# A change to a kernel

A Trainium2 kernel in raw Bass. Each change is traced through the code before it is run; then its result is given, and at the end why.

## The inputs

From the reference program:

~~~python
D_MODEL = 1024
BATCH = 1
SEQ = 128
DEPTH = 2
DEC_BATCH = 1
DEC_SEQ = 256
PAST_LEN = 128
GRID_W = 64
D_CONV = 512
CONV_K = 31
N_HEADS = 8
QK_NOPE = 64
QK_ROPE = 32
QK_DIM = QK_NOPE + QK_ROPE
V_DIM = 64
Q_LORA = 256
KV_LORA = 128
N_GROUPS = 4
EXPERTS_PER_GROUP = 4
N_EXPERTS = N_GROUPS * EXPERTS_PER_GROUP
TOP_K_IN_GROUP = 2
D_EXPERT = 256
ROPE_BASE = 10000.0
Q_BLOCK = 128
EPS = 1e-6
IN_W = 2 * D_CONV + Q_LORA + KV_LORA + QK_ROPE + 2 * D_MODEL
kernel_name = 'hybrid_conv_mla_hmoe_diffusion_step'
~~~

The reference program's inputs, by name, type and shape:

~~~text
x_prompt: float32 [1, 128, 1024]
x_sample: float32 [1, 256, 1024]
cache_ckv: float32 [1, 2, 128, 128]
cache_krope: float32 [1, 2, 128, 32]
c: float32 [1, 1024]
c_ctx: float32 [1024]
w_ada: float32 [2, 1024, 6144]
b_ada: float32 [2, 6144]
norm1: float32 [2, 1024]
w_in: float32 [2, 1024, 3488]
q_lora_norm: float32 [2, 256]
w_uq: float32 [2, 256, 768]
kv_lora_norm: float32 [2, 128]
w_ukv: float32 [2, 128, 1024]
q_norm: float32 [2, 96]
k_norm: float32 [2, 96]
w_o: float32 [2, 512, 1024]
conv_dw: float32 [2, 31, 512]
conv_dw_b: float32 [2, 512]
conv_ln_g: float32 [2, 512]
conv_ln_b: float32 [2, 512]
w_pw2: float32 [2, 512, 1024]
w_out: float32 [2, 1024, 1024]
norm2: float32 [2, 1024]
w_group: float32 [2, 1024, 4]
b_group: float32 [2, 4]
w_expert: float32 [2, 1024, 16]
b_expert: float32 [2, 16]
w1: float32 [2, 16, 1024, 256]
w3: float32 [2, 16, 1024, 256]
w2: float32 [2, 16, 256, 1024]
~~~

## The kernel

This version passes the check below. Parts that the changes do not touch are left out, as marked.

~~~python
from contextlib import ExitStack
import numpy as np
import concourse.bass as bass
from concourse import mybir
F32 = mybir.dt.float32
I32 = mybir.dt.int32
F32R = mybir.dt.float32r
ALU = mybir.AluOpType
ACT = mybir.ActivationFunctionType
AX_X = mybir.AxisListType.X
P = 128
LAYERS = 2
D = 1024
KD = D // P
CTX, LAT, PAST = 128, 256, 128
TOK = CTX + LAT
TT = TOK // P
KEYS = TOK + PAST
KT = KEYS // P
GRID_W = 64
DC = 512
KC = DC // P
TAPS = 31
HALF = TAPS // 2
# ... lines 25 to 28 left out
LAT_W = QL + KVL + ROPE
SMALL = 328
GROUPS, EPG = 4, 4
EXPERTS = GROUPS * EPG
FE = 256
EPS = 1e-6
U_CTX = HALF
U_LAT = HALF + CTX + HALF
U_W = U_LAT + LAT + HALF
Z_W = U_W - 2 * HALF
Z_LAT = CTX + HALF
UNIT = 2048
SLOTS = 6
ADA_UNITS = 6 * D * KD // UNIT
ADA_FIRST = 2 * D * KD // UNIT
# ... lines 44 to 47 left out
def pre_stream():
# ... lines 49 to 53 left out
    for c in range(KD):
        out += [("gate", c), ("ada", next(ada))]
    nxt = iter(range(ADA_FIRST))
    for name in ("wo", "pw2"):
        for c in range(2):
            out += [(name, c), ("next", next(nxt))]
    for c in range(4):
        out.append(("wout", c))
        if c < 4 - NEXT_LAST:
            out.append(("next", next(nxt)))
    return out + [("next", n) for n in nxt]
# ... lines 65 to 67 left out
GROUP_UNITS = 3 * EPG
SPLIT = [e for e in PRE if e[0] in ("lat", "glu", "gate", "wo", "pw2", "wout")]
# ... lines 70 to 73 left out
def place_of(n):
    if SPLIT_AT[("gate", 0)] <= n < EARLY_SPLITS:
        return (n - SPLIT_AT[("gate", 0)]) % 2
# ... lines 77 to 80 left out
_FIELDS = [("b_ada", 48), ("norm1", KD), ("norm2", KD), ("dw", KC * TAPS), ("dw_b", KC), ("ln_g", KC),
           ("ln_b", KC), ("q_lora", QL // P), ("kv_lora", 1), ("q_norm", QK), ("k_norm", QK),
           ("route_b", GROUPS + EXPERTS), ("route_w", KD * (GROUPS + EXPERTS)),
# ... lines 84 to 89 left out
NR = GROUPS + EXPERTS
C_ID, C_ONE, C_TRI, C_SLOT, C_SEL, C_ROPE, C_ORD, C_ADA = 0, 128, 256, 384, 512, 514, 514 + 64, 514 + 68
NCONST = C_ADA + 16
CONV_TMP = 2 * KD - 3
CONV_GLU = [0, 8, 8, 10]
CONV_GATES = [12, 6, 6, 6, 6, 6, 6, 9]
# ... lines 96 to 106 stand in the diff
    while n < PRE_UNITS and PRE[n][0] in ("ada", "next"):
        out.append(PRE[n])
        n += 1
    return out
LATT_AFTER = 2
def pre_jobs():
    jobs = []
    def add(name, index, taker, bank=None):
        if bank is None:
            bank = add.next
            add.next = (add.next + 1) % add.banks
        jobs.append((name, index, bank, taker))
# ... lines 119 to 132 left out
    for c in range(KC):
# ... lines 134 to 145 left out
    for c in range(KD):
        add("gate", 2 * c, "act")
        add("gate", 2 * c + 1, "act")
# ... lines 149 to 185 left out
JOBS = pre_jobs()
# ... lines 187 to 189 left out
TAKEN = {}
# ... lines 191 to 196 left out
def build(nc, wfirst, wpre, wmoe, x0, cond, par_in, const_in, x_out, ckv_out, kr_out):
    ctx = ExitStack()
    with ctx:
# ... lines 200 to 205 left out
        def place(name, n, dt=F32, at=None):
            assert name not in names
            names.add(name)
            if at is None:
                at = region(n)
            return nc.alloc_sbuf_tensor_at(name, [P, n], dt, offset=at)[:, :]
# ... lines 212 to 215 left out
        def v3(a, c):
            return a.rearrange("p (c n) -> p c n", c=c)
# ... lines 218 to 232 left out
        rounds, before = counts[0:1, 0:LAYERS], counts[0:1, LAYERS:2 * LAYERS + 1]
# ... lines 234 to 237 left out
        gates_at = region(2 * KD * TOK)
        gates = v3(place("gates", 2 * KD * TOK, at=gates_at), 2 * KD)
        h = gates[:, 0:KD, :]
        conv_tmp = v3(place("conv_tmp", 2 * Z_W, at=gates_at + 4 * CONV_TMP * TOK), 2)
        conv_at = region(KC * (U_W + Z_W) + 8)
        u = v3(place("u", KC * U_W, at=conv_at), KC)
        z = v3(place("z", KC * Z_W, at=up32(conv_at + 4 * KC * U_W)), KC)
        cT_hi = v3(place("cT_hi", KC * TOK, F32R, at=conv_at), KC)
# ... lines 246 to 251 left out
        o_at = q_at + 4 * UNIT
        o = v3(place("o", TT * DC, at=o_at), TT)
        cT_lo = v3(place("cT_lo", KC * TOK, F32R, at=o_at + 4 * TT * DC), KC)
        assert o_at + 4 * (TT * DC + KC * TOK) <= k_at + 4 * KT * H * QK
        places_at = region(4 * UNIT)
        qT = v3(place("qT", H * TOK, at=places_at), H)
        kT = v3(place("kT", H * KEYS, at=places_at + 4 * H * TOK), H)
        w_hi = [place(f"w_hi{n}", UNIT, F32R, at=places_at + 4 * 2 * UNIT * n) for n in range(2)]
        w_lo = [place(f"w_lo{n}", UNIT, F32R, at=places_at + 4 * (2 * n + 1) * UNIT) for n in range(2)]
        w_hi.append(place("w_hi2", UNIT, F32R, at=v_at))
        w_lo.append(place("w_lo2", UNIT, F32R, at=q_at))
        w_hi.append(place("w_hi3", UNIT, F32R, at=o_at))
        w_lo.append(place("w_lo3", UNIT, F32R, at=conv_at))
        work_at = region(3 * TOK + 2 * TOK + KEYS + 1024)
        probs = v3(place("probs", 3 * TOK, at=work_at), 3)
        cq = v3(place("cq", TT * QL, at=work_at), TT)
        ckv = v3(place("ckv", TT * KVL, at=work_at + 4 * TT * QL), TT)
        probsT_at = work_at + 4 * 3 * TOK
        probsT = v3(place("probsT", 2 * TOK, at=probsT_at), 2)
        cqT = v3(place("cqT", 2 * TOK, at=probsT_at), 2)
        ckvT_at = probsT_at + 4 * 2 * TOK
        ckvT = place("ckvT", KEYS, at=ckvT_at)
        scratch_at = ckvT_at + 4 * KEYS
        scratch = v3(place("scratch", 1024, at=scratch_at), 2)
# ... lines 276 to 291 stand in the diff
        def sm(n):
            at[0] += n
            return small[:, at[0] - n:at[0]]
        lat_ss = sm(6)
        kr_ss = sm(KT)
        lat_r = sm(6)
        head_r = sm(56)
        row_max = head_r[:, 0:H * TT]
        row_sum = head_r[:, H * TT:2 * H * TT]
        head_ss = sm(TT * NR)
        lg = v3(head_ss, TT)
        best = sm(TT)
        tie = v3(sm(TT * 4), TT)
        low = sm(TT)
        oh_g = v3(sm(TT * 4), TT)
        oh_sum = v3(sm(TT * 4), TT)
        oh_1 = v3(sm(TT * 4), TT)
        oh_2 = v3(sm(TT * 4), TT)
        ex = v3(sm(TT * 5), TT)
        e_own = v3(sm(TT * 4), TT)
        e_rest = v3(sm(TT * 4), TT)
        m1 = sm(TT)
        m2 = sm(TT)
        gw = sm(TT)
        dn = sm(TT)
        v1 = sm(TT)
        v2 = sm(TT)
        cw = v3(sm(TT * 4), TT)
# ... lines 320 to 326 stand in the diff
        ident = const[:, C_ID:C_ID + P]
        ones = const[:, C_ONE:C_ONE + P]
        tri = const[:, C_TRI:C_TRI + P]
        slot_no = const[:, C_SLOT:C_SLOT + P]
        sel = const[:, C_SEL:C_SEL + 2]
# ... lines 332 to 337 left out
        dw = pf("dw").rearrange("p (c n) -> p c n", c=KC)
        def slot(s, n=1):
            return ring[:, s * UNIT:(s + n) * UNIT]
# ... lines 341 to 366 left out
        hg_hi_done = sem("hg_hi_done")
# ... lines 368 to 395 left out
        pick_ready = sem("pick_ready")
        pickT_full = sem("pickT_full")
        pickT_taken = sem("pickT_taken")
        hg_full = sem("hg_full")
        hg_dve = sem("hg_dve")
# ... lines 401 to 437 left out
        def make_hi(eng, base, use16, n):
# ... lines 439 to 443 left out
            nc.scalar.activation(w_hi[place_of(n)], slot(pre_slot(at)), ACT.Copy).then_inc(split_hi, 1)
# ... lines 445 to 448 left out
        def lower(out, whole, leading):
            return nc.vector.tensor_tensor(out, whole, leading.bitcast(F32), ALU.subtract)
# ... lines 451 to 504 left out
        def _(pool):
            pool.dma_start(par, par_in[0]).then_inc(par_loaded, 16)
            with pool.Fori(0, LAYERS) as l:
# ... lines 508 to 514 left out
                for tap in range(1, TAPS):
                    if tap > 2:
                        pool.wait_ge(pool_order, 2 * tap - 3)
                    nc.gpsimd.tensor_scalar(conv_tmp[:, tap % 2, :], u[:, 0, tap:tap + Z_W], dw[:, 0, tap:tap + 1], None,
                                            ALU.mult).then_inc(pool_order, 1)
# ... lines 520 to 531 left out
        def _(pe):
# ... lines 533 to 538 left out
            def transposes(out, srcs):
                for n, src in enumerate(srcs):
                    m = nc.tensor.transpose(out[:, n * P:(n + 1) * P], src, ident)
                    if n == 0 and len(srcs) > 1:
                        first(m)
                return m
            def product(out, lhs, rhs):
                n = len(lhs)
                for i in range(n):
                    m = mm(out, lhs[i], rhs[i], start=(i == 0), stop=(i == n - 1))
                    if i == 0 and n > 1:
                        first(m)
                return m
# ... lines 552 to 578 left out
            for n in range(ADA_FIRST + 1):
                if n < ADA_FIRST:
# ... lines 581 to 583 left out
                    ada_rows_of(slot(n % SLOTS), ps[:, n % 2, :]).then_inc(ada_full, 1)
                if n:
# ... lines 586 to 589 left out
                    ada_columns(ps[:, 2 + n % 2, :], (n - 1) % 2).then_inc(adaT_full, 1)
            assert not held
            with pe.Fori(0, LAYERS) as l:
# ... lines 593 to 597 left out
                def begin(name, index=0, source=None):
                    j = JOB[(name, index)]
                    bank = JOBS[j][2]
                    earlier = [(n, i) for n, i, b, _ in JOBS[:j] if b == bank][-1:] + ([source] if source else [])
                    last = {TAKEN[e][0]: e for e in sorted(earlier, key=lambda e: TAKEN[e][1])}
# ... lines 603 to 617 left out
                def ada(entry):
                    if stage:
                        last = stage.pop()
                        out = begin("adaT", last)
                        wait_taken(pe, l, "ada", last)
                        ada_columns(out, JOB_ADA[last] % 2).then_inc(psum_full, 1)
# ... lines 624 to 692 left out
                product(out[:, 0:Z_W], [ones] * KC, [z[:, c, :] for c in range(KC)]).then_inc(psum_full, 1)
# ... lines 694 to 704 left out
                def scores(i):
# ... lines 706 to 709 left out
                    product(out[:, 0:n], [qT[0:QK, hd, t * P:(t + 1) * P]], [keys]).then_inc(psum_full, 1)
# ... lines 711 to 729 left out
                last = None
                for i in range(H * TT + 2):
                    if i < H * TT:
                        scores(i)
                    if i >= 2:
# ... lines 735 to 737 left out
                        last = turned
# ... lines 739 to 755 left out
                widen("pw2", 2, pairs(cT_hi, cT_lo, KC, 0, TOK), lambda i: pe.wait_ge(conv_act, l + 1) if i == 0 else None)
# ... lines 757 to 771 left out
                n = TT * GROUPS
                mm(out[:, 0:n], tri, oh_g.rearrange("p t g -> p (t g)"), start=True, stop=False)
                mm(out[:, GROUPS:n], ones, oh_sum[:, 0:TT - 1, :].rearrange("p t g -> p (t g)"), start=False, stop=True)
                mm(out[:, n:n + GROUPS], ones, oh_sum[:, TT - 1, :], start=True, stop=True).then_inc(psum_full, 1)
                for j in range(2 * TT):
                    t, half = divmod(j, 2)
                    out = begin("hrow", j)
                    transposes(out, [h[:, half * 4 + b, t * P:(t + 1) * P] for b in range(4)]).then_inc(psum_full, 1)
                assert not held
                pe.wait_ge(routed, l + 1)
# ... lines 782 to 793 stand in the diff
                                       start=(t + part == 0), stop=(t == TT - 1 and part == 1))
# ... lines 795 to 816 stand in the diff
                        held.append(split_used)
                    def turn(e):
                        pe.wait_ge(hm_ready, i * EPG + (e + 1))
                        if e < 2:
                            pe.wait_ge(pickT_taken, i + 1)
                        else:
                            pe.wait_ge(hT_taken, i * EPG + (e - 1))
                        transposes(ps[:, 6 + e % 2, :], [hm[:, e % 2, b * P:(b + 1) * P] for b in range(2)]
                                   ).then_inc(hT_full, 1)
                    def down(e):
                        m = GROUP_AT[("down", e, 0)]
                        wait_made(pe, mbase, m)
                        pe.wait_ge(hT_taken, i * EPG + (e + 1))
                        hi, lo = v3(w_hi[m % MOE_PLACES], 2), v3(w_lo[m % MOE_PLACES], 2)
                        for half in range(2):
                            a, b = half * 512, (half + 1) * 512
                            m = split_product(
                                ps[:, half, :], [(hT_hi[:, e % 2, c, :], hT_lo[:, e % 2, c, :]) for c in range(2)],
                                [(hi[:, c, a:b], lo[:, c, a:b]) for c in range(2)], start=(e == 0), stop=(e == EPG - 1))
                        m.then_inc(w2_done, 1)
                        held.append(split_used)
# ... lines 838 to 862 stand in the diff
                        mm(ps[:, bank, 0:TOK], y_lo[:, c * P:(c + 1) * P], pickT, start=False, stop=True
                           ).then_inc(back_full, 1)
                    assert not held
                with pe.Fori(0, n) as p:
                    i0 = pe.snap(done + p * GROUPS)
# ... lines 868 to 876 stand in the diff
            count = [0]
            def chain(ins):
                count[0] += 1
                ins.then_inc(act_order, 1)
                act.wait_ge(act_order, count[0])
# ... lines 882 to 886 left out
            af(cond_sb[:, :, :], cond_sb[:, :, :], ACT.Silu).then_inc(cond_ready, 1)
            act.wait_ge(set_up, 1)
            with act.Fori(0, LAYERS) as l:
# ... lines 890 to 895 left out
                def norm(which):
                    for c in range(KD):
# ... lines 898 to 901 left out
                        af(h[:, c, :], x[:, c, :], ACT.Square).then_inc(sq_ready, 1)
# ... lines 903 to 905 left out
                    af(rs[:, 0:TOK], ps_of("ss", which)[:, 0:TOK], ACT.Sqrt, bias=eps[:, 0:1],
                       scale=1.0 / D).then_inc(taken["act"], 1)
# ... lines 908 to 910 left out
                    for c in range(KD):
                        act.wait_ge(xn_ready, l * 2 * KD + (which * KD + c + 1))
                        out, done_sem = (h, h_raw) if which else (h_hi, h_hi_done)
                        for st, (a, b) in enumerate(((0, CTX), (CTX, TOK))):
                            m = af(out[:, c, a:b], h[:, c, a:b], ACT.Identity, bias=mod[:, 24 * which + c, st:st + 1],
# ... lines 916 to 927 left out
                af(lat_r[:, 3:6], lat_ss[:, 3:6], ACT.Sqrt, bias=eps[:, 0:1], scale=1.0 / KVL).then_inc(lat_rms, 1)
                hi(3)
                hi(4)
                for c in range(KC):
# ... lines 932 to 934 left out
                    af(sig[:, c % 2, :], ps_of("glu_b", c)[:, 0:TOK], ACT.Sigmoid).then_inc(taken["act"], 1)
# ... lines 936 to 938 left out
                for j in range(2 * TT):
# ... lines 940 to 943 left out
                    elif n_sq == 0:
                        wait_taken(act, l, "glu_a", KC - 1)
                    src = ps_of("q", j)[:, 0:H * QK // 2]
                    af(scratch[:, n_sq % 2, 0:H * QK // 2], src, ACT.Square).then_inc(squared, 1)
# ... lines 948 to 950 left out
                for t in range(KT):
# ... lines 952 to 954 left out
                    af(scratch[:, n_sq % 2, :], src, ACT.Square).then_inc(squared, 1)
                    af(k[:, t, :, 0:NOPE], src.rearrange("p (h d) -> p h d", h=H), ACT.Copy).then_inc(taken["act"], 1)
                    n_sq += 1
                    wait_full(act, l, "v", t)
                    af(v[:, t, :], ps_of("v", t), ACT.Copy).then_inc(taken["act"], 1)
                act.wait_ge(head_summed, l + 1)
                af(head_r[:, 0:24], head_ss[:, 0:24], ACT.Sqrt, bias=eps[:, 1:2], scale=1.0)
                af(head_r[:, 24:56], head_ss[:, 24:56], ACT.Sqrt, bias=eps[:, 0:1], scale=1.0 / QK).then_inc(head_rooted, 1)
                for c in range(2 * KD):
                    wait_full(act, l, "gate", c)
                    if c == CONV_TMP:
                        act.wait_ge(conv_pool_done, l + 1)
                    af(gates[:, c, :], ps_of("gate", c)[:, 0:TOK], ACT.Sigmoid).then_inc(taken["act"], 1)
                    if c % 2 and 8 + c // 2 < EARLY_SPLITS:
                        hi(8 + c // 2)
                for hd in range(H):
                    wait_full(act, l, "qT", hd)
                    af(qT[0:QK, hd, :], ps_of("qT", hd)[0:QK, 0:TOK], ACT.Copy).then_inc(taken["act"], 1)
                    if hd == 3:
                        wait_taken(act, l, "mean")
                        af(u[:, :, HALF:HALF + Z_W], z[:, :, :], ACT.Square).then_inc(z_squared, 1)
                wait_full(act, l, "var")
                af(rs[:, :], ps_of("var")[:, 0:Z_W], ACT.Sqrt, bias=eps[:, 0:1], scale=1.0 / DC).then_inc(taken["act"], 1)
                for hd in range(H):
                    wait_full(act, l, "kT", hd)
                    af(kT[0:QK, hd, :], ps_of("kT", hd)[0:QK, :], ACT.Copy).then_inc(taken["act"], 1)
# ... lines 981 to 988 left out
                def copy_pT(i):
# ... lines 990 to 992 left out
                    af(probsT[:, i % 2, 0:n], ps_of("pT", i)[:, 0:n], ACT.Copy).then_inc(taken["act"], 1)
# ... lines 994 to 1000 left out
                for c in range(4):
                    wait_full(act, l, "oT", c)
                    af(oT_hi[:, c, :], ps_of("oT", c)[:, 0:TOK], ACT.Copy).then_inc(oT_hi_done, 1)
# ... lines 1004 to 1006 left out
                for c in range(KC):
                    m = af(z[:, c, :], z[:, c, :], ACT.Silu, scale=pf("ln_g")[:, c:c + 1], bias=pf("ln_b")[:, c:c + 1])
                chain(m)
                for c in range(KC):
                    af(cT_hi[:, c, 0:CTX], z[:, c, 0:CTX], ACT.Copy)
                    af(cT_hi[:, c, CTX:TOK], z[:, c, Z_LAT:Z_W], ACT.Copy).then_inc(cT_hi_done, 1)
                hi(EARLY_SPLITS + 3)
                hi(EARLY_SPLITS + 4)
                for c in range(KD):
                    act.wait_ge(sum_raw, l * KD + (c + 1))
                    af(h_hi[:, c, :], gates[:, c, :], ACT.Copy).then_inc(sum_hi_done, 1)
# ... lines 1018 to 1022 left out
                for j in range(2 * TT):
                    t, half = divmod(j, 2)
                    if j == 0:
                        act.wait_ge(ex_in, l + 1)
                        af(ex, ex, ACT.Exp).then_inc(ex_out, 1)
                    wait_full(act, l, "hrow", j)
                    af(hrow_hi[:, t, half * 512:(half + 1) * 512], ps_of("hrow", j), ACT.Copy).then_inc(hrow_hi_done, 1)
                act.wait_ge(routed, l + 1)
                n = passes(act, l)
# ... lines 1032 to 1040 stand in the diff
                    def hi(m):
                        act.wait_ge(w_landed[pre_slot(m)], m16 + turns_in(m))
# ... lines 1043 to 1049 stand in the diff
                        act.wait_ge(pickT_full, i + 1)
                        af(pickT, ps[:, 6, 0:TOK], ACT.Copy).then_inc(pickT_taken, 1)
                    def silu(e):
                        act.wait_ge(hid_full, i * EPG + (e + 1))
                        if e >= 2:
                            act.wait_ge(hm_ready, i * EPG + (e - 1))
                        af(hs[:, e % 2, :], ps[:, 2 + e % 2, 0:FE], ACT.Silu).then_inc(silu_done, 1)
                    def hT(e):
                        act.wait_ge(hT_full, i * EPG + (e + 1))
                        if e >= 2:
                            act.wait_ge(w2_done, i * EPG + (e - 1))
                        af(hT_hi[:, e % 2, :, :], v3(ps[:, 6 + e % 2, 0:FE], 2), ACT.Copy).then_inc(hT_hi_done, 1)
# ... lines 1062 to 1083 stand in the diff
            vs = nc.vector.tensor_scalar
            stt = nc.vector.scalar_tensor_tensor
            copy = nc.vector.tensor_copy
            count = [0]
            def mark(ins):
# ... lines 1089 to 1104 left out
            copy(condp[:, :, 0:2], cond_sb[:, :, :]).then_inc(condp_ready, 1)
# ... lines 1106 to 1108 left out
            for n in range(ADA_FIRST + 1):
                if n < ADA_FIRST:
# ... lines 1111 to 1113 left out
                    copy(ada_rows[:, n % 2, :], ps[:, n % 2, 0:ADA_COLS]).then_inc(ada_taken, 1)
                if n:
                    dve.wait_ge(adaT_full, n)
                    add_bias(mod_next[:, 2 * n - 2:2 * n, :], ps[:, 2 + n % 2, 0:4],
# ... lines 1118 to 1121 left out
            with dve.Fori(0, LAYERS) as l:
# ... lines 1123 to 1142 left out
                def ada(entry):
                    if stage:
                        kind, n = last = stage.pop()
                        wait_full(dve, l, "adaT", last)
# ... lines 1147 to 1149 left out
                        add_bias(out, ps_of("adaT", last)[:, 0:4], pf("b_ada")[:, b0:b0 + 2]).then_inc(taken["dve"], 1)
                    if entry is not None:
# ... lines 1152 to 1155 left out
                        copy(ada_rows[:, order % 2, :], ps_of("ada", entry)[:, 0:ADA_COLS]).then_inc(taken["dve"], 1)
# ... lines 1157 to 1190 left out
                for t in range(TT):
# ... lines 1192 to 1194 left out
                    copy(kr[:, t, :], src[:, QL + KVL:QL + KVL + ROPE]).then_inc(taken["dve"], 1)
# ... lines 1196 to 1219 left out
                for c in range(KC):
# ... lines 1221 to 1228 left out
                    if c == LATT_AFTER:
                        mark(copy(ckvT[:, TOK:KEYS], pf("cache_ckv")))
                        for n in range(3):
# ... lines 1232 to 1234 left out
                            vs(dst, ps_of("latT", n)[:, 0:TOK], part, None, ALU.mult).then_inc(taken["dve"], 1)
# ... lines 1236 to 1321 left out
                def copy_pT(i):
# ... lines 1323 to 1326 left out
                    copy(probsT[:, i % 2, 0:n], ps_of("pT", i)[:, 0:n]).then_inc(taken["dve"], 1)
# ... lines 1328 to 1334 left out
                for t in range(TT):
                    vt(o[:, t, :].rearrange("p (h d) -> p h d", h=H), ps[:, 5 + t, :].rearrange("p (h d) -> p h d", h=H),
                       bc_head(row_sum[:, t * H:(t + 1) * H], VD), ALU.mult).then_inc(taken["dve"], 1)
                lo(EARLY_SPLITS)
                dve.wait_ge(ckv_stored, l * 32 + 32)
                for c in range(4):
                    dve.wait_ge(oT_hi_done, l * 4 + (c + 1))
                    lower(oT_lo[:, c, :], ps_of("oT", c)[:, 0:TOK], oT_hi[:, c, :]).then_inc(taken["dve"], 1)
                lo(EARLY_SPLITS + 1)
                lo(EARLY_SPLITS + 2)
                for c in range(KC):
                    dve.wait_ge(cT_hi_done, l * KC + (c + 1))
# ... lines 1347 to 1358 left out
                def finish_sum(c):
                    dve.wait_ge(sum_hi_done, l * KD + (c + 1))
                    lower(h_lo[:, c, :], gates[:, c, :], h_hi[:, c, :]).then_inc(merged, 1)
                for c in range(KD):
                    wait_full(dve, l, "pw2", c)
                    vt(gates[:, c, :], gates[:, c, :], ps_of("pw2", c)[:, 0:TOK], ALU.mult).then_inc(taken["dve"], 1)
# ... lines 1365 to 1412 left out
                vt(oh_sum[:, 2, :], oh_sum[:, 1, :], oh_g[:, 2, :], ALU.add).then_inc(onehot_ready, 1)
                vt(ex[:, :, 0:4], g_lg, b4(best), ALU.subtract)
                for t in range(TT):
                    own = tmp16[:, t * 16:(t + 1) * 16].rearrange("p (e g) -> p e g", e=EPG)
                    mark(vt(own, lg[:, t, GROUPS:NR].rearrange("p (g e) -> p e g", g=GROUPS),
                            oh_g[:, t, :].unsqueeze(1).broadcast_to([P, EPG, GROUPS]), ALU.mult))
                dve.wait_ge(dve_order, count[0])
                chain(nc.vector.tensor_reduce(e_own.rearrange("p t e -> p (t e)"),
                                              tmp16.rearrange("p (n g) -> p n g", g=GROUPS), AX_X, ALU.add))
                chain(nc.vector.tensor_reduce(m1, e_own, AX_X, ALU.max))
                chain(one_hot(oh_1, e_own, m1))
                chain(stt(e_rest, oh_1, -3.0e38, e_own, ALU.mult, ALU.add))
# ... lines 1425 to 1429 left out
                chain(vt(tie, rank[:, 0:TT, :], oh_g, ALU.mult))
                chain(nc.vector.tensor_reduce(pos, tie, AX_X, ALU.add))
                nc.vector.tensor_reduce(most[:, 0:1], rank[:, TT, :], AX_X, ALU.max).then_inc(taken["dve"], 1)
                wait_taken(dve, l, "rank")
                chain(vs(most[:, 1:2], most[:, 0:1], float(P), 1.0, ALU.is_gt, ALU.add))
                chain(vs(most[:, 2:3], most[:, 0:1], float(2 * P), None, ALU.is_gt))
                chain(vt(most[:, 1:2], most[:, 1:2], most[:, 2:3], ALU.add))
                mark(copy(rounds[0:1, bass.ts(l, 1)], most[0:1, 1:2]))
                chain(copy(low[0:1, 0:1], before[0:1, bass.ts(l, 1)]))
                chain(stt(low[0:1, 1:2], most[0:1, 1:2], float(GROUPS), low[0:1, 0:1], ALU.mult, ALU.add))
                copy(before[0:1, bass.ds(l + 1, 1)], low[0:1, 1:2]).then_inc(routed, 1)
                dve.wait_ge(ex_out, l + 1)
                mark(nc.vector.tensor_reduce(gw, ex[:, :, 0:4], AX_X, ALU.add))
                chain(vs(dn, ex[:, :, 4], 1.0, None, ALU.add))
                chain(vt(dn, dn, gw, ALU.mult))
                chain(nc.vector.reciprocal(v1, dn))
                chain(vt(v2, v1, ex[:, :, 4], ALU.mult))
                mark(vt(cw, oh_1, b4(v1), ALU.mult))
                chain(vt(cw2, oh_2, b4(v2), ALU.mult))
                chain(vt(cw, cw, cw2, ALU.add))
                for j in range(2 * TT):
                    t, half = divmod(j, 2)
                    dve.wait_ge(hrow_hi_done, l * 2 * TT + (j + 1))
                    a, b = half * 512, (half + 1) * 512
                    lower(hrow_lo[:, t, a:b], ps_of("hrow", j), hrow_hi[:, t, a:b]).then_inc(taken["dve"], 1)
                dve.wait_ge(routed, l + 1)
# ... lines 1456 to 1506 stand in the diff
                        dve.wait_ge(back_full, i * KD + (c + 1))
                        for st, (a, b) in enumerate(((0, CTX), (CTX, TOK))):
                            m = stt(x[:, c, a:b], ps[:, bank, a:b], mod[:, 40 + c, st:st + 1], x[:, c, a:b],
                                    ALU.mult, ALU.add)
                        m.then_inc(x_moe, 1)
                    dve.wait_ge(x_moe, i * KD + 2 * KD)
                with dve.Fori(0, n) as p:
                    i0 = dve.snap(done + p * GROUPS)
                    make_pick(0)
                    lo = make_lo_of(i0)
                    lo(0)
# ... lines 1518 to 1527 stand in the diff
    kk, n = w.shape
    return w.reshape(kk // P, P, n // cols, cols).transpose(2, 1, 0, 3).reshape(n // cols, P, kk // P * cols)
def _unit(a):
    out = np.zeros((P, UNIT), np.float32)
    out[:, :a.shape[1]] = a
    return out[None]
def _pre_units(w, l):
    w_in = w["w_in"][l]
    i0, i3 = 2 * DC, 2 * DC + LAT_W
    glu = w_in[:, :i0].reshape(D, 2, KC, P).transpose(0, 2, 1, 3).reshape(D, i0)
    latent = _fold(w_in[:, i0:i3], LAT_W).reshape(P, 2, 4 * LAT_W)
    ukv = w["w_ukv"][l].reshape(KVL, H, NOPE + VD)
    ukv = np.concatenate([ukv[:, :, :NOPE].reshape(KVL, -1), ukv[:, :, NOPE:].reshape(KVL, -1)], axis=1)
    by = {"lat": np.concatenate([_unit(latent[:, n]) for n in range(2)]), "glu": _fold(glu, 256),
          "gate": _fold(w_in[:, i3:], 256), "uq": _unit(_fold(w["w_uq"][l], H * QK)[0]), "ukv": _unit(ukv),
          "pw2": _fold(w["w_pw2"][l], 512), "wo": _fold(w["w_o"][l], 512), "wout": _fold(w["w_out"][l], 256),
          "ada": _fold(w["w_ada"][l], ADA_COLS), "next": _fold(w["w_ada"][(l + 1) % LAYERS], ADA_COLS)}
    return np.stack([by[kind][n] for kind, n in PRE])
def _moe_units(w, l):
    w13 = np.concatenate([w["w1"][l], w["w3"][l]], axis=2)
    up = w13.reshape(EXPERTS, 2, 4, P, 2 * FE).transpose(0, 1, 3, 2, 4).reshape(EXPERTS, 2, P, UNIT)
    down = w["w2"][l].reshape(EXPERTS, 2, P, D).transpose(0, 2, 1, 3).reshape(EXPERTS, P, UNIT)
    return np.stack([np.stack([up[g * EPG + e, half] if kind == "up" else down[g * EPG + e] for kind, e, half in GROUP])
                     for g in range(GROUPS)])
def _columns(a):
    return a.reshape(-1, P).T
def _params(w, l):
    row = lambda a: np.broadcast_to(a.reshape(1, -1), (P, a.size))
    route = np.concatenate([w["w_group"][l], w["w_expert"][l]], axis=1)
    parts = {
        "b_ada": np.concatenate([_columns(w["b_ada"][l])[:, 16:], _columns(w["b_ada"][(l + 1) % LAYERS])[:, :16]], axis=1),
        "norm1": _columns(w["norm1"][l]), "norm2": _columns(w["norm2"][l]),
        "dw": w["conv_dw"][l].reshape(TAPS, KC, P).transpose(2, 1, 0).reshape(P, -1),
# ... lines 1561 to 1605 left out
~~~

## The check

Each version is built for the chip and then run in the instruction-level simulator with its race detector on. The run must end, and the outputs must be finite and agree with the reference within bounds. A version can fail by a data race, a semaphore race, a deadlock, NaN or inf, wrong values, a read of memory that it has not written, or a refusal by the build. The simulator fills memory that was never written with NaN and refuses most reads of bytes that still belong to an earlier tile. The race detector takes semaphore waits and drains, with what follows from them, as order. Queue order serves between TensorE's matmuls and transposes, except in the row-tile case below; on another engine it does not order a compute instruction's write after an earlier compute instruction's read, whatever the distance. It also counts as data races, when nothing orders them, two engines on one PSUM bank and 32-partition quadrant, reads included; two matmuls from different row tiles of one tiling mode into one bank and quadrant; and two Pool instructions in which different Q7 cores both read or both write the same 16 partitions, the cores being counted from each operand's start partition. A wait on an engine's compute instruction covers its earlier compute instructions. Most reads of SBUF or PSUM bytes last written under another tensor's name are refused, padding included.

## Change 1, to the kernel above

~~~diff
--- before.py
+++ after.py
@@ -96,11 +96,18 @@
 EXPERT_STEPS = [("split", 3), ("split", 4), ("places", 0), ("gate", 0), ("split", 5), ("turn", 0), ("split", 6),
                 ("gate", 1), ("split", 7), ("split", 8), ("turn", 1), ("split", 9), ("gate", 2), ("split", 10),
                 ("turn", 2), ("split", 11), ("gate", 3), ("split", 12), ("turn", 3), ("split", 13), ("gather", 0),
-                ("split", 14), ("sum", 0), ("sum", 1), ("gather", 1)]
-BACK_BANKS = (6, 4, 0, 1, 7, 5, 6, 4)
-def group_steps(last):
+                ("gather", 1), ("split", 14), ("sum", 0), ("sum", 1), ("weights", 0), ("gather", 2), ("gather", 3)]
+BACK_BANKS = (6, 0, 7, 1, 4, 5, 6, 0)
+PAIR = 2
+QUARTERS = 4
+STEPS_TO = {("quarter", 0): 1, ("quarter", 1): 2, ("weights", 0): 3, ("weights", 1): 4, ("quarter", 2): 5,
+            ("quarter", 3): 6}
+def gathers_next(g):
+    return g % PAIR == PAIR - 1 and g < GROUPS - 1
+def group_steps(g):
     return [(kind, n) for kind, n in EXPERT_STEPS
-            if not (last and (kind == "gather" or kind == "split" and n >= GROUP_UNITS))]
+            if not (kind in ("weights", "gather") and not gathers_next(g)
+                    or kind == "split" and n >= GROUP_UNITS and g == GROUPS - 1)]
 def adas_after(kind, c):
     n = PRE_AT[(kind, c)] + 1
     out = []
@@ -276,16 +283,18 @@
         sig = v3(place("sig", 2 * TOK, at=scratch_at), 2)
         oT_hi = v3(place("oT_hi", 4 * TOK, F32R, at=work_at), 4)
         oT_lo = v3(place("oT_lo", 4 * TOK, F32R, at=work_at + 4 * 4 * TOK), 4)
-        hg_hi = v3(place("hg_hi", KD * P, F32R, at=gates_at), KD)
-        hg_lo = v3(place("hg_lo", KD * P, F32R, at=gates_at + 4 * KD * P), KD)
+        hg_hi = v3(place("hg_hi", KD * PAIR * P, F32R, at=gates_at), KD)
+        hg_lo = v3(place("hg_lo", KD * PAIR * P, F32R, at=gates_at + 4 * KD * PAIR * P), KD)
+        assert 2 * KD * PAIR * P <= KD * TOK + UNIT
         hs = v3(place("hs", 2 * FE, at=gates_at + 4 * (KD * TOK + UNIT)), 2)
         hm = v3(place("hm", 2 * FE, at=gates_at + 4 * (KD * TOK + UNIT + 2 * FE)), 2)
         y_hi = place("y_hi", D, F32R, at=work_at)
         y_lo = place("y_lo", D, F32R, at=work_at + 4 * D)
         hT_hi = place("hT_hi", 2 * FE, F32R, at=work_at + 4 * 2 * D).rearrange("p (s c n) -> p s c n", s=2, c=2)
         hT_lo = place("hT_lo", 2 * FE, F32R, at=work_at + 4 * (2 * D + 2 * FE)).rearrange("p (s c n) -> p s c n", s=2, c=2)
-        pick = v3(place("pick", TT * P, F32R, at=work_at + 4 * (2 * D + 4 * FE)), TT)
         pickT = place("pickT", TOK, F32R, at=conv_at + 4 * UNIT)
+        pick = v3(place("pick", TT * PAIR * P, F32R, at=conv_at + 4 * (UNIT + TOK)), TT)
+        assert UNIT + TOK + TT * PAIR * P <= KC * (U_W + Z_W) + 8
         unused = v3(place("unused", 4 * LAT_W, at=k_at), 4)
         assert where[0] <= nc.sbuf_usable_end
         at = [0]
@@ -320,7 +329,7 @@
         cw2 = v3(sm(TT * 4), TT)
         pos = sm(TT)
         most = sm(4)
-        cwg = sm(4)
+        cwg = sm(PAIR * EPG)
         assert at[0] <= SMALL
         tmp16 = scratch[:, 0, 0:TT * 16]
         ps = ctx.enter_context(nc.psum_tensor("ps", [P, 8, 512], F32))
@@ -782,12 +791,19 @@
                 n = passes(pe, l)
                 wait_taken(pe, l, "hrow", 2 * TT - 1)
                 settle(pe)
-                def gather(i, half):
-                    if half == 0:
-                        pe.wait_ge(pick_ready, i + 1)
-                    for c in range(4):
-                        out = ps[:, 4 + half, c * P:(c + 1) * P]
-                        f = 4 * half + c
+                def gather_weights(i):
+                    for b in range(PAIR):
+                        n = FE + b * EPG
+                        product(ps[:, 7, n:n + EPG], [pick[:, t, b * P:(b + 1) * P].bitcast(F32) for t in range(TT)],
+                                [cw[:, t, :] for t in range(TT)]).then_inc(hg_full, 1)
+                def gather(i, quarter):
+                    if quarter == 0:
+                        pe.wait_ge(pick_ready, i + PAIR)
+                    if quarter >= 2:
+                        pe.wait_ge(hg_dve, i * 3 + STEPS_TO["quarter", quarter - 2])
+                    for c in range(2):
+                        out = ps[:, 4 + quarter % 2, c * PAIR * P:(c + 1) * PAIR * P]
+                        f = 2 * quarter + c
                         for t in range(TT):
                             for part, src in enumerate((hrow_hi, hrow_lo)):
                                 m = mm(out, src[:, t, f * P:(f + 1) * P], pick[:, t, :],
@@ -795,22 +811,21 @@
                                 if c + t + part == 0:
                                     first(m)
                     m.then_inc(hg_full, 1)
-                    if half == 1:
-                        product(ps[:, 7, FE:FE + EPG], [pick[:, t, :].bitcast(F32) for t in range(TT)],
-                                [cw[:, t, :] for t in range(TT)]).then_inc(hg_full, 1)
-                def group_round(i, last):
+                def group_round(i, g):
                     mbase = pe.snap(splits_before(pe, l, i) + PRE_SPLITS)
                     nxt = pe.snap(i + 1)
+                    at = g % PAIR * P
                     def up(e, half):
                         m = GROUP_AT[("up", e, half)]
                         wait_made(pe, mbase, m)
-                        if e == 0:
-                            pe.wait_ge(hg_dve, i * 3 + (half + 1))
+                        if e == 0 and g % PAIR == 0:
+                            pe.wait_ge(hg_dve, i * 3 + STEPS_TO["quarter", 2 * half + 1])
                         if e >= 2 and half == 0:
                             pe.wait_ge(hm_ready, i * EPG + (e - 1))
                         hi, lo = v3(w_hi[m % MOE_PLACES], 4), v3(w_lo[m % MOE_PLACES], 4)
                         m = split_product(
-                            ps[:, 2 + e % 2, :], [(hg_hi[:, 4 * half + d, :], hg_lo[:, 4 * half + d, :]) for d in range(4)],
+                            ps[:, 2 + e % 2, :], [(hg_hi[:, 4 * half + d, at:at + P], hg_lo[:, 4 * half + d, at:at + P])
+                                                   for d in range(4)],
                             [(hi[:, d, :], lo[:, d, :]) for d in range(4)], start=(half == 0), stop=(half == 1))
                         if half == 1:
                             m.then_inc(hid_full, 1)
@@ -838,25 +853,29 @@
                     up(0, 0)
                     up(0, 1)
                     pe.wait_ge(x_moe, i * KD + KD)
-                    transposes(ps[:, 6, :], [pick[:, t, :].bitcast(F32) for t in range(TT)]).then_inc(pickT_full, 1)
+                    transposes(ps[:, 6, :], [pick[:, t, at:at + P].bitcast(F32) for t in range(TT)]
+                               ).then_inc(pickT_full, 1)
                     for e in range(EPG - 1):
                         up(e + 1, 0)
                         turn(e)
                         up(e + 1, 1)
                         down(e)
                     turn(EPG - 1)
-                    if not last:
+                    if gathers_next(g):
                         gather(nxt, 0)
+                        gather(nxt, 1)
                     down(EPG - 1)
-                    if not last:
-                        gather(nxt, 1)
+                    if gathers_next(g):
+                        gather_weights(nxt)
+                        gather(nxt, 2)
+                        gather(nxt, 3)
                     for c, bank in enumerate(BACK_BANKS):
                         if c == 0:
                             pe.wait_ge(y_dve, i * 2 + 1)
-                        if c == 2:
+                        if c == 3:
                             pe.wait_ge(y_dve, i * 2 + 2)
-                        if not last and c in (1, 4):
-                            pe.wait_ge(hg_dve, nxt * 3 + (1 if c == 1 else 3))
+                        if gathers_next(g) and bank in (7, 4, 5):
+                            pe.wait_ge(hg_dve, nxt * 3 + STEPS_TO[{7: ("weights", 1), 4: ("quarter", 2), 5: ("quarter", 3)}[bank]])
                         if c >= 6:
                             pe.wait_ge(x_moe, i * KD + (KD + c - 5))
                         first(mm(ps[:, bank, 0:TOK], y_hi[:, c * P:(c + 1) * P], pickT, start=True, stop=False))
@@ -868,9 +887,11 @@
                     pe.wait_ge(x_moe, i0 * KD + KD)
                     gather(i0, 0)
                     gather(i0, 1)
-                    with pe.Fori(0, GROUPS - 1) as g:
-                        group_round(pe.snap(i0 + g), last=False)
-                    group_round(pe.snap(i0 + (GROUPS - 1)), last=True)
+                    gather_weights(i0)
+                    gather(i0, 2)
+                    gather(i0, 3)
+                    for g in range(GROUPS):
+                        group_round(pe.snap(i0 + g) if g else i0, g)
         @block.scalar
         def _(act):
             af = nc.scalar.activation
@@ -1032,9 +1053,10 @@
                 rewind()
                 wait_taken(act, l, "hrow", 2 * TT - 1)
                 settle(act)
-                def gathered(i, half):
-                    act.wait_ge(hg_full, i * 3 + (half + 1))
-                    af(hg_hi[:, 4 * half:4 * half + 4, :], v3(ps[:, 4 + half, :], 4), ACT.Copy).then_inc(hg_hi_done, 1)
+                def gathered(i, quarter):
+                    act.wait_ge(hg_full, i * 3 + STEPS_TO["quarter", quarter])
+                    af(hg_hi[:, 2 * quarter:2 * quarter + 2, :], v3(ps[:, 4 + quarter % 2, :], 2), ACT.Copy
+                       ).then_inc(hg_hi_done, 1)
                 def make_hi_of(i):
                     mbase = act.snap(splits_before(act, l, i) + PRE_SPLITS)
                     m16 = act.snap(landed16(act, l, i) + 16 * (PRE_UNITS // SLOTS))
@@ -1043,7 +1065,7 @@
                         act.wait_ge(split_used, mbase + (m - MOE_PLACES + 1))
                         af(w_hi[m % MOE_PLACES], slot(pre_slot(m)), ACT.Copy).then_inc(split_hi, 1)
                     return hi
-                def group_round(i, last):
+                def group_round(i, g):
                     hi = make_hi_of(i)
                     nxt = act.snap(i + 1)
                     def places(_):
@@ -1062,22 +1084,21 @@
                     def total(half):
                         act.wait_ge(w2_done, i * EPG + EPG)
                         af(y_hi[:, half * 512:(half + 1) * 512], ps[:, half, :], ACT.Copy).then_inc(y_hi_done, 1)
-                    for kind, n in group_steps(last):
+                    for kind, n in group_steps(g):
                         if kind == "gather":
                             gathered(nxt, n)
-                        else:
+                        elif kind != "weights":
                             {"split": hi, "places": places, "gate": silu, "turn": hT, "sum": total}[kind](n)
                 with act.Fori(0, n) as p:
                     i0 = act.snap(done + p * GROUPS)
                     hi = make_hi_of(i0)
                     hi(0)
                     hi(1)
-                    gathered(i0, 0)
-                    gathered(i0, 1)
+                    for quarter in range(QUARTERS):
+                        gathered(i0, quarter)
                     hi(2)
-                    with act.Fori(0, GROUPS - 1) as g:
-                        group_round(act.snap(i0 + g), last=False)
-                    group_round(act.snap(i0 + (GROUPS - 1)), last=True)
+                    for g in range(GROUPS):
+                        group_round(act.snap(i0 + g) if g else i0, g)
         @block.vector
         def _(dve):
             vt = nc.vector.tensor_tensor
@@ -1456,51 +1477,54 @@
                 n = passes(dve, l)
                 rewind()
                 def make_pick(g):
-                    for t in range(TT):
-                        m = vs(pick[:, t, :], slot_no, pos[:, t:t + 1], oh_g[:, t, bass.ts(g, 1)],
-                               ALU.is_equal, ALU.mult)
-                    m.then_inc(pick_ready, 1)
-                def gathered(i, half):
-                    dve.wait_ge(hg_hi_done, i * 2 + (half + 1))
-                    lower(hg_lo[:, 4 * half:4 * half + 4, :], v3(ps[:, 4 + half, :], 4),
-                          hg_hi[:, 4 * half:4 * half + 4, :]).then_inc(hg_dve, 1)
-                    if half == 1:
-                        dve.wait_ge(hg_full, i * 3 + 3)
-                        copy(cwg, ps[:, 7, FE:FE + EPG]).then_inc(hg_dve, 1)
+                    for b in range(PAIR):
+                        for t in range(TT):
+                            m = vs(pick[:, t, b * P:(b + 1) * P], slot_no, pos[:, t:t + 1], oh_g[:, t, g + b:g + b + 1],
+                                   ALU.is_equal, ALU.mult)
+                        m.then_inc(pick_ready, 1)
+                def weighed(i):
+                    dve.wait_ge(hg_full, i * 3 + STEPS_TO["weights", 1])
+                    for b in range(PAIR):
+                        n = FE + b * EPG
+                        copy(cwg[:, b * EPG:(b + 1) * EPG], ps[:, 7, n:n + EPG]).then_inc(hg_dve, 1)
+                def gathered(i, quarter):
+                    dve.wait_ge(hg_hi_done, i * 2 + (quarter + 1))
+                    lower(hg_lo[:, 2 * quarter:2 * quarter + 2, :], v3(ps[:, 4 + quarter % 2, :], 2),
+                          hg_hi[:, 2 * quarter:2 * quarter + 2, :]).then_inc(hg_dve, 1)
                 def make_lo_of(i):
                     mbase = dve.snap(splits_before(dve, l, i) + PRE_SPLITS)
                     def lo(m):
                         dve.wait_ge(split_hi, mbase + (m + 1))
                         lower(w_lo[m % MOE_PLACES], slot(pre_slot(m)), w_hi[m % MOE_PLACES]).then_inc(split_lo, 1)
                     return lo
-                def group_round(i, g, last):
+                def group_round(i, g):
                     lo = make_lo_of(i)
                     nxt = dve.snap(i + 1)
                     def gated(e):
                         dve.wait_ge(silu_done, i * EPG + (e + 1))
-                        if e == 0:
-                            dve.wait_ge(hg_dve, i * 3 + 3)
+                        if e == 0 and g % PAIR == 0:
+                            dve.wait_ge(hg_dve, i * 3 + STEPS_TO["weights", 1])
                         if e >= 2:
                             dve.wait_ge(hT_full, i * EPG + (e - 1))
-                        stt(hm[:, e % 2, :], hs[:, e % 2, :], cwg[:, e:e + 1], ps[:, 2 + e % 2, FE:2 * FE],
+                        stt(hm[:, e % 2, :], hs[:, e % 2, :], cwg[:, g % PAIR * EPG + e:g % PAIR * EPG + e + 1], ps[:, 2 + e % 2, FE:2 * FE],
                             ALU.mult, ALU.mult).then_inc(hm_ready, 1)
                     def hT(e):
                         dve.wait_ge(hT_hi_done, i * EPG + (e + 1))
                         lower(hT_lo[:, e % 2, :, :], v3(ps[:, 6 + e % 2, 0:FE], 2), hT_hi[:, e % 2, :, :]
                               ).then_inc(hT_taken, 1)
                     def places(_):
-                        if not last:
+                        if gathers_next(g):
                             dve.wait_ge(pickT_full, i + 1)
-                            make_pick(g_next)
+                            make_pick(g + 1)
                     def total(half):
                         dve.wait_ge(y_hi_done, i * 2 + (half + 1))
                         a, b = half * 512, (half + 1) * 512
                         lower(y_lo[:, a:b], ps[:, half, :], y_hi[:, a:b]).then_inc(y_dve, 1)
-                    if not last:
-                        g_next = dve.snap(g + 1)
-                    for kind, n in group_steps(last):
+                    for kind, n in group_steps(g):
                         if kind == "gather":
                             gathered(nxt, n)
+                        elif kind == "weights":
+                            weighed(nxt)
                         else:
                             {"split": lo, "places": places, "gate": gated, "turn": hT, "sum": total}[kind](n)
                     for c, bank in enumerate(BACK_BANKS):
@@ -1518,10 +1542,12 @@
                     lo(1)
                     gathered(i0, 0)
                     gathered(i0, 1)
+                    weighed(i0)
+                    gathered(i0, 2)
+                    gathered(i0, 3)
                     lo(2)
-                    with dve.Fori(0, GROUPS - 1) as g:
-                        group_round(dve.snap(i0 + g), g, last=False)
-                    group_round(dve.snap(i0 + (GROUPS - 1)), None, last=True)
+                    for g in range(GROUPS):
+                        group_round(dve.snap(i0 + g) if g else i0, g)
                     chain(vs(pos, pos, -float(P), None, ALU.add))
                     rewind()
 def _fold(w, cols):
~~~

### Trace

1. Hunks in order.
   - EXPERT_STEPS, BACK_BANKS, PAIR=2, STEPS_TO, `gathers_next`: step order, banks of the back products.
   - Places: hg_hi and hg_lo double to 2048 floats each; pick doubles to 768 and moves from work_at to conv_at.
   - `cwg` grows from 4 to 8.
   - PE: `gather` by quarters in banks 4/5, `gather_weights` in bank 7, back waits, groups unrolled.
   - ACT: `gathered` by quarter, groups unrolled.
   - DVE: `make_pick` for two groups, `weighed`, `gathered`, `gated` index, groups unrolled.

2. Space. hg ends at 4096 floats; hs begins at 3072+2048 = 5120, so the assert holds and hs, hm stay clear. U_W = 429 and Z_W = 399, so the conv region is 4·828+8 = 3320. w_lo3 takes 0..2048, pickT 2048..2432, pick 2432..3200; the assert holds. The `sm` sums give 6+4+6+56+60 = 132, then 286 through `most`, and 294 with cwg, under 328. No `region` call changes, so the total is unmoved.

3. Who last used the bytes? Pick lies in z (z starts near float 1720). z is last read by the ACT copies into cT_hi and by DVE work after `dve.wait_ge(cT_hi_done, ...)`. DVE passes that wait and the routing chain long before `make_pick(0)`. In the next layer z is rewritten before it is read; DVE has by then waited on `back_full`, which PE posts after its last pick read. Pool's conv channel 0 reaches only about float 2119, below pick.
   hg_lo now covers floats 2048..4096, the end of h and gates 8 to 10. h is dead after the hrow transposes, which ACT and PE wait out with `wait_taken(..., "hrow", 2 * TT - 1)`; DVE's own write follows hg_hi_done. The gate columns end in the merge sums, before norm2. conv_tmp starts at column 13·384 = 4992, beyond hg_lo. Lines 246 to 251 are left out; no printed line places anything else between 3072 and 5120.

4. Semaphore bases. Per pair, hg_full gets 4 quarters + 2 weights = 6 = 2·3, so `i * 3` fits an even i. hg_dve likewise gets 4+2. hg_hi_done gets 4, so `i * 2` fits. pick_ready gets 2 per `make_pick`, and PE waits i+PAIR. PE order is q0, q1, weights, weights, q2, q3, giving 1..6 as in STEPS_TO; DVE's order in both the preamble and EXPERT_STEPS is the same. With i0=0: ACT waits 1, 2, 5, 6. With nxt=2: base 6, waits 7, 8, 11, 12. These fit too. Each counter has one engine raising it, in queue order.

5. Does pick get overwritten under a reader? At g=1 `places` waits `pickT_full, i + 1`, posted by the group's last PE read of pick; earlier gathers and weights precede it on PE. `make_pick(2)` reads oh_g columns 2 and 3, in bounds. At g=0, 2 and 3 no pick is made. The next pass's `make_pick(0)` follows `back_full` of group 3. Write-after-read is closed throughout, and `pos` is rewritten only after the same waits.

6. Quarters. Out is `ps[:, 4 + quarter % 2, c*256:(c+1)*256]`, two features per 512-float bank. The c=1 start clears bits of a finished c=0 group, harmless. q2 reuses bank 4 after `hg_dve` step 1, which DVE posts after ACT's read (hg_hi_done), so both readers are out. q3 waits step 2 for bank 5. ACT copies a [P, 2, 256] view to hg_hi[:, 2q:2q+2, :]; shapes agree, and four quarters fill all eight features.

7. Readers of hg. up(0,0) uses features 0..3 and waits STEPS_TO quarter 1 = 2; up(0,1) waits quarter 3 = 6. At g=1 the same data is read at columns 128..256, already covered by the PE's waits at g=0. ACT overwrites hg_hi for nxt after `hg_full`, posted by gather(nxt,0), which PE issues after up(3,1); no reader remains.

8. Weights. product writes bank 7, columns 256..260 and 260..264. The other bank 7 user, turn(3), is drained by ACT and DVE: down(3) waits `hT_taken, i * EPG + 4` before gather_weights. DVE copies only after step 4, so it never reads while the second product writes. At pass start bank 7 is free, by the `hrow` wait on a layer's first pass and by the x_moe wait on later ones; turn(1) comes after up(0,1), which waited step 6. `gated` at g even waits step 4 and reads columns 0..3; g odd reads 4..7. DVE rewrites cwg after hT(3), which depends on hm_ready of e=3, so its old reads are finished.

9. Back banks (6,0,7,1,4,5,6,0).
   - c=0: bank 6 was drained at hT(2), which down(2) awaited; y_dve +1 is waited here.
   - c=1: bank 0 was read by total(0), done with y_dve +1.
   - c=2: bank 7 waits weights step 4 where a gather ran.
   - c=3: bank 1 waits y_dve +2, total(1).
   - c=4, 5: banks 4 and 5 wait steps 5 and 6; y half 1 is ready since c=3.
   - c=6: bank 6 waits x_moe +1, which is c=0. c=7: bank 0 waits x_moe +2, which is c=1. Both match.
   The next down(0) into banks 0 and 1 follows the x_moe wait before pickT. gather(nxt,0) into bank 4 at g=1 is later than that wait as well, which covers g=0's back in banks 4 and 5.

10. Deadlock? At g=1 PE does turn(3), gather 0 and 1, down(3), weights, gather 2 (needs DVE quarter 0). ACT does turn 3, split 13, gather 0, gather 1, split 14, sums, gather 2, 3. split 14 needs 11 units used, unit 14 sharing place 2 with unit 10 if MOE_PLACES is 4. The sums need w2_done, which PE posts before gather 2. DVE reaches quarter 0 before the sums. Then back c=0 needs the sums, which need nothing from it. The preamble closes the same way: ACT and DVE reach quarter 0 after two splits, before anything that needs group 0's products. No cycle appears.
   `held` after down(3): gather_weights calls `first` on its first matmul through `product`, so the pending split_used is still delivered before `assert not held`.

11. Splits are dropped only for n >= 12 at g=3, as before, so `splits_before` still counts right.

12. Build. Operands keep their kinds: F32R pick written by DVE, bitcast to F32 for transposes and weights, N=256 within a bank. Four unrolled groups call `snap` more often than the loop plus one copy did; the register budget cannot be seen, and the Trainium skill does not say.

13. Weighing: no wait, bank or byte range was left open by the printed lines. The riskiest new access is q2's write into bank 4 while quarter 0 is being read, closed by `pe.wait_ge(hg_dve, i * 3 + STEPS_TO["quarter", quarter - 2])`. Residual risks are an unseen tenant of the gates gap and registers. The forecast is a pass.

Verdict before the run: it passes the check (chance of passing: 79 in 100).

### Result

The version passed the check. It also gave the right result on a Trainium2 chip.

## Why change 1 passed

A near version failed with a data race:

~~~text
PsumBankConflict: PSUM bank conflict (core 0): DVE READ(ps) and the earlier PE WRITE(ps) both use PSUM bank 7, partitions 0-31, and nothing orders them: the earlier instruction is PE instruction #1652 and engine DVE is only synchronized with PE instructions through #1649.
Prior Instruction I-3620 :  PE Matmult out=[dt.float32@ps_set+3844:[[4096, 128], [1, 4]]] in=[dt.float32@small_61_set+263:[[328, 128], [1, 4]], dt.float32@pick_105_set+640:[[768, 128], [1, 128]]] start_tensor_calc=False stop_tensor_calc=True tile_size=(128, 128) tile_position=(0, 0)  update:S[hg_full]++1
[cut]
~~~

From that version to this one (the hunks that bear on the fault; 10 others are left out):

~~~diff
--- before.py
+++ after.py
@@ -1479,6 +1484,6 @@
                         m.then_inc(pick_ready, 1)
                 def weighed(i):
+                    dve.wait_ge(hg_full, i * 3 + STEPS_TO["weights", 1])
                     for b in range(PAIR):
-                        dve.wait_ge(hg_full, i * 3 + (b + 1))
                         n = FE + b * EPG
                         copy(cwg[:, b * EPG:(b + 1) * EPG], ps[:, 7, n:n + EPG]).then_inc(hg_dve, 1)
~~~

The near version broke in PSUM bank 7. `gather_weights` writes two products there, one for each group of the pair, at columns 256 and 260, and DVE copies both to `cwg`.

In the near version `weighed` waited inside its loop, `dve.wait_ge(hg_full, i * 3 + (b + 1))`, so the copy for b=0 could start after the first product, while PE was still writing the second. The near version's order of `hg_full` increments is not printed (in change 1 base + 1 is quarter 0); that base + 1 stood for the first product there is inferred from the message. The message fits exactly. Its PE write is at 3844 = 7·512 + 260, and its pick operand at 640 = 2·256 + 128, so it is t=2, b=1, the last matmul of the second product. DVE is known to be past only #1649, three matmuls before #1652: the end of the first product. The columns differ, but the bank and the quadrants are the same.

Change 1 waits once before the loop, `dve.wait_ge(hg_full, i * 3 + STEPS_TO["weights", 1])`, that is base + 4, the value reached at the second product's increment. Both copies then come after both products.

The rule is printed in the check, and the Trainium skill's PSUM page agrees: accesses by two engines to one bank and quadrant collide whatever the columns. That page also says the chip raises an error there. The near version has no chip run shown.

The trace in hindsight. Step 8 decided it: "DVE copies only after step 4, so it never reads while the second product writes", which is precisely the order that the near version lacked. Step 13 named quarter 2's write into bank 4 as the riskiest access; its closing line holds, though the near run broke at bank 7. The recount agrees: `small` reaches 294 of 328, the conv region is 3320 floats, and ACT's `STEPS_TO` waits are 1, 2, 5, 6 and then 7, 8, 11, 12. Step 3 rested on left-out lines for the gates gap, step 10 on the unseen `MOE_PLACES` and `first`, and step 12 on an unseen register budget. The pass settles the tenant, the delivery of `held` and the registers for this build.

To carry over. When one PSUM bank and quadrant receives several products that another engine reads one by one, check that the first read waits for the last product written there, or that the writer waits for each read before it writes the next product (as PE does before quarter 2 in bank 4), since disjoint columns of a bank do not separate the engines.
